# A change to a kernel

A Trainium2 kernel in Tile. Each change is traced through the code before it is run; then its result is given, and at the end why.

## The reference

~~~python
import jax, jax.numpy as jnp
from jax import lax
import numpy as np
D_MODEL = 1024
BATCH = 1
SEQ = 2048
DEPTH = 1
GRID_W = 64
HEAD_DIM = 64
A_HEADS = D_MODEL // (2 * HEAD_DIM)
A_KV_HEADS = A_HEADS // 4
A_WINDOW = 128
A_BLOCK = 128
B_HEADS = D_MODEL // (2 * HEAD_DIM)
B_KH_MAX = 8
B_KW = 16
D_FF = 4 * D_MODEL
EPS = 1e-6
A_WIDTH = A_HEADS * HEAD_DIM
A_KV_WIDTH = A_KV_HEADS * HEAD_DIM
B_WIDTH = B_HEADS * HEAD_DIM
IN_WIDTH = A_WIDTH + 2 * A_KV_WIDTH + 3 * B_WIDTH + 2 * D_MODEL
kernel_name = "hybrid_window_gqa_natten_gated_encoder"
def rms_norm(x, g):
    xf = x.astype(jnp.float32)
    var = jnp.mean(xf * xf, axis=-1, keepdims=True)
    return (xf * lax.rsqrt(var + EPS)).astype(x.dtype) * g
def alibi_slopes(n):
    return 2.0 ** (-8.0 * jnp.arange(1, n + 1, dtype=jnp.float32) / n)
def windowed_gqa(q, k, v, sink):
    b, s, _, d = q.shape
    nb = s // A_BLOCK
    grp = A_HEADS // A_KV_HEADS
    qb = q.reshape(b, nb, A_BLOCK, A_KV_HEADS, grp, d)
    pad = ((0, 0), (A_BLOCK, A_BLOCK), (0, 0), (0, 0))
    kp = jnp.pad(k, pad)
    vp = jnp.pad(v, pad)
    slopes = alibi_slopes(A_HEADS).reshape(A_KV_HEADS, grp)
    sink_f = sink.astype(jnp.float32).reshape(A_KV_HEADS, grp)
    scale = d ** -0.5
    def block(i):
        qi = qb[:, i]
        ki = lax.dynamic_slice_in_dim(kp, i * A_BLOCK, 3 * A_BLOCK, axis=1)
        vi = lax.dynamic_slice_in_dim(vp, i * A_BLOCK, 3 * A_BLOCK, axis=1)
        q_pos = i * A_BLOCK + jnp.arange(A_BLOCK)
        k_pos = (i - 1) * A_BLOCK + jnp.arange(3 * A_BLOCK)
        dist = jnp.abs(q_pos[:, None] - k_pos[None, :])
        valid = (dist <= A_WINDOW) & (k_pos[None, :] >= 0) & (k_pos[None, :] < s)
        sc = jnp.einsum('bqkgd,bskd->bkgqs', qi, ki).astype(jnp.float32) * scale
        sc = sc - slopes[:, :, None, None] * dist.astype(jnp.float32)
        sc = jnp.where(valid, sc, -jnp.inf)
        sink_col = jnp.broadcast_to(sink_f[None, :, :, None, None], sc.shape[:-1] + (1,))
        p = jax.nn.softmax(jnp.concatenate([sc, sink_col], axis=-1), axis=-1)[..., :-1]
        return jnp.einsum('bkgqs,bskd->bqkgd', p.astype(v.dtype), vi)
    out = lax.map(block, jnp.arange(nb))
    return jnp.moveaxis(out, 0, 1).reshape(b, s, A_WIDTH)
def neighborhood_attn(q, k, v, rpb):
    b, s, h, d = q.shape
    rows = s // GRID_W
    kh = min(B_KH_MAX, rows)
    qg = q.reshape(b, rows, GRID_W, h, d)
    kg = k.reshape(b, rows, GRID_W, h, d)
    vg = v.reshape(b, rows, GRID_W, h, d)
    cols = jnp.arange(GRID_W)
    col_start = jnp.clip(cols - B_KW // 2, 0, GRID_W - B_KW)
    col_idx = col_start[:, None] + jnp.arange(B_KW)[None, :]
    dc = col_idx - cols[:, None] + (B_KW - 1)
    rpb_f = rpb.astype(jnp.float32)
    scale = d ** -0.5
    def row(r):
        r0 = jnp.clip(r - kh // 2, 0, rows - kh)
        kr = lax.dynamic_slice_in_dim(kg, r0, kh, axis=1)
        vr = lax.dynamic_slice_in_dim(vg, r0, kh, axis=1)
        kn = kr[:, :, col_idx]
        vn = vr[:, :, col_idx]
        qr = lax.dynamic_index_in_dim(qg, r, axis=1, keepdims=False)
        sc = jnp.einsum('bchd,brckhd->bhcrk', qr, kn).astype(jnp.float32) * scale
        dr = r0 + jnp.arange(kh) - r + (B_KH_MAX - 1)
        bias = rpb_f[:, dr[:, None, None], dc[None, :, :]]
        sc = sc + jnp.transpose(bias, (0, 2, 1, 3))[None]
        p = jax.nn.softmax(sc.reshape(b, h, GRID_W, kh * B_KW), axis=-1)
        p = p.reshape(b, h, GRID_W, kh, B_KW).astype(v.dtype)
        return jnp.einsum('bhcrk,brckhd->bchd', p, vn)
    out = lax.map(row, jnp.arange(rows))
    return jnp.moveaxis(out, 0, 1).reshape(b, s, B_WIDTH)
def setup_inputs(seed: int = 0) -> dict:
    key = jax.random.key(seed)
    ks = jax.random.split(key, 14)
    f32 = jnp.float32
    def nrm(k, shape, scale):
        return jax.random.normal(k, shape, f32) * scale
    return {
        "x": nrm(ks[0], (BATCH, SEQ, D_MODEL), 1.0),
        "norm_mix": 1.0 + nrm(ks[1], (DEPTH, D_MODEL), 0.02),
        "w_in": nrm(ks[2], (DEPTH, D_MODEL, IN_WIDTH), D_MODEL ** -0.5),
        "b_gate": nrm(ks[3], (DEPTH, 2 * D_MODEL), 0.01),
        "sink": nrm(ks[4], (DEPTH, A_HEADS), 0.5),
        "rpb": nrm(ks[5], (DEPTH, B_HEADS, 2 * B_KH_MAX - 1, 2 * B_KW - 1), 0.1),
        "w_proj_a": nrm(ks[6], (DEPTH, A_WIDTH, D_MODEL), A_WIDTH ** -0.5),
        "w_proj_b": nrm(ks[7], (DEPTH, B_WIDTH, D_MODEL), B_WIDTH ** -0.5),
        "w_out": nrm(ks[8], (DEPTH, D_MODEL, D_MODEL), D_MODEL ** -0.5),
        "norm_mlp": 1.0 + nrm(ks[9], (DEPTH, D_MODEL), 0.02),
        "w_up": nrm(ks[10], (DEPTH, D_MODEL, D_FF), D_MODEL ** -0.5),
        "w_down": nrm(ks[11], (DEPTH, D_FF, D_MODEL), D_FF ** -0.5),
        "norm_final": 1.0 + nrm(ks[12], (D_MODEL,), 0.02),
    }
def reference(x, norm_mix, w_in, b_gate, sink, rpb, w_proj_a, w_proj_b, w_out,
              norm_mlp, w_up, w_down, norm_final):
    b, s, _ = x.shape
    sizes = [A_WIDTH, A_KV_WIDTH, A_KV_WIDTH, B_WIDTH, B_WIDTH, B_WIDTH, D_MODEL, D_MODEL]
    offsets = [int(o) for o in np.cumsum(sizes)[:-1]]
    for l in range(DEPTH):
        h = rms_norm(x, norm_mix[l])
        z = h @ w_in[l]
        q_a, k_a, v_a, q_b, k_b, v_b, g_a, g_b = jnp.split(z, offsets, axis=-1)
        y_a = windowed_gqa(q_a.reshape(b, s, A_HEADS, HEAD_DIM),
                           k_a.reshape(b, s, A_KV_HEADS, HEAD_DIM),
                           v_a.reshape(b, s, A_KV_HEADS, HEAD_DIM), sink[l])
        y_b = neighborhood_attn(q_b.reshape(b, s, B_HEADS, HEAD_DIM),
                                k_b.reshape(b, s, B_HEADS, HEAD_DIM),
                                v_b.reshape(b, s, B_HEADS, HEAD_DIM), rpb[l])
        gates = jax.nn.sigmoid((jnp.concatenate([g_a, g_b], axis=-1) + b_gate[l])
                               .astype(jnp.float32)).astype(x.dtype)
        merged = (gates[..., :D_MODEL] * (y_a @ w_proj_a[l])
                  + gates[..., D_MODEL:] * (y_b @ w_proj_b[l]))
        x = x + merged @ w_out[l]
        h2 = rms_norm(x, norm_mlp[l])
        x = x + jnp.square(jax.nn.relu(h2 @ w_up[l])) @ w_down[l]
    return rms_norm(x, norm_final)
_drawn_inputs = setup_inputs
def setup_inputs(seed=0):
    import zlib
    import numpy as np
    out = dict(_drawn_inputs(seed))
    spreads = {}
    factors = {'norm_mix': 8.0,
     'b_gate': 39.19,
     'sink': 8.0,
     'rpb': 6.998,
     'norm_mlp': 9.203,
     'norm_final': 8.252}
    for name, (base, spread) in spreads.items():
        noise = np.random.default_rng([zlib.crc32(name.encode()), seed]).standard_normal(out[name].shape)
        drawn = base * np.exp(spread * noise) if base else spread * noise
        out[name] = __import__('jax').numpy.asarray(drawn.astype(out[name].dtype))
    for name, factor in factors.items():
        out[name] = (out[name] * factor).astype(out[name].dtype)
    return out
~~~

## The kernel

This version passes the check below. Parts that the changes do not touch are left out, as marked.

~~~python
# ... lines 1 to 4 stand in the diff
from concourse.masks import make_identity
from concourse._compat import with_exitstack
F32 = mybir.dt.float32
F32R = mybir.dt.float32r
AF = mybir.ActivationFunctionType
ALU = mybir.AluOpType
PSUM = bass.MemoryType.PSUM
DRAM = bass.MemoryType.DRAM
D = 1024
S = 2048
HD = 64
AH = 8
BH = 8
FF = 4096
EPS = 1e-6
P = 128
KC = D // P
NB = 4
BT = 512
ROWS = 32
GW = 64
NEG = -1.0e30
O_QA, O_KA, O_VA, O_QB, O_KB, O_VB, O_GA, O_GB = 0, 512, 640, 768, 1280, 1792, 2304, 3328
B_R0 = [0, 4, 12, 20]
B_NR = [12, 16, 16, 12]
B_C0 = [0, 8, 24, 40]
B_W = [24, 32, 32, 24]
B_USE = [(0, 1), (0, 2), (0, 2), (1, 2), (1, 2), (2, 2), (2, 2), (3, 1)]
T_ROWS = 26
T_RO = 12
T_COFF = [8, 8, 8, 15]
T_W = [24, 32, 32, 24]
JT = [0, 1, 1, 2]
IT = [0, 1, 1, 2]
def bias_layout():
    off, at = {}, 0
    start = []
    for j in (0, 1, 3):
        start.append(at)
        for i in (0, 1, 3):
            off[(JT[j], IT[i])] = at - start[-1]
            at += B_NR[i] * B_W[j]
        start.append(at)
    return off, start, at
def host_constants():
    import numpy as np
# ... lines 51 to 54 left out
    off, start, total = bias_layout()
    mb = np.zeros((128, total), np.float32)
    at = 0
    for j in (0, 1, 3):
        for i in (0, 1, 3):
# ... lines 60 to 62 left out
            kc = B_C0[j] + np.arange(B_W[j])
            rs = np.clip(r - 4, 0, ROWS - 8)
            cs = np.clip(c - 8, 0, GW - 16)
            okr = (kr[None] >= rs[:, None]) & (kr[None] < rs[:, None] + 8)
            okc = (kc[None] >= cs[:, None]) & (kc[None] < cs[:, None] + 16)
            ok = okr[:, None, :, None] & okc[None, :, None, :]
            n = B_NR[i] * B_W[j]
            mb[:, at : at + n] = np.where(ok.reshape(128, n), np.float32(0), np.float32(NEG))
            at += n
    return da, mb
@with_exitstack
def encoder_layer(ctx, tc, x, norm_mix, w_in, b_gate, sink, rpb, w_pa, w_pb, w_out,
                  norm_mlp, w_up, w_down, norm_final, dist_a, mask_b, out):
    nc = tc.nc
    V, A, G, PE, SY = nc.vector, nc.scalar, nc.gpsimd, nc.tensor, nc.sync
    def pool(name, side=None, space=None, stack=None):
        kw = {"reuse_waits": "tile"} if space is not DRAM else {}
        if side:
            kw["side"] = side
        if space:
            kw["space"] = space
        return (stack or ctx).enter_context(tc.tile_pool(name=name, bufs=1, **kw))
    cp = pool("cp", side="left")
    wp = pool("wp", side="right")
    dp = pool("dp", space=DRAM)
    pp = pool("pp", space=PSUM)
    n_ps = [0]
    def psum(tag, bufs):
        n_ps[0] += 1
        return pp.tile([P, 512], F32, tag=tag, bufs=bufs, name=f"{tag}_{n_ps[0]}")
    n_t = [0]
    def T(pl, shape, dt, tag, bufs):
        n_t[0] += 1
        return pl.tile(shape, dt, tag=tag, bufs=bufs, name=f"{tag}_{n_t[0]}")
    ident = cp.tile([P, P], F32, name="ident")
    make_identity(nc, ident)
    g_mix = cp.tile([P, KC], F32, name="g_mix")
# ... lines 100 to 107 stand in the diff
    def bcast(ap1d, n):
        return bass.AP(ap1d.tensor, ap1d.offset, [[0, P], [1, n]])
    qs_a = [dp.tile([2, P, S], F32, name=f"qs_a{t}") for t in range(4)]
    qs_b = [dp.tile([2, P, S], F32, name=f"qs_b{t}") for t in range(4)]
# ... lines 112 to 118 stand in the diff
    x2d = [dp.tile([BT, D], F32, name=f"x2d{b}") for b in range(NB)]
    tabs = [dp.tile([BH, T_ROWS * w], F32, name=f"tab{n}") for n, w in enumerate((24, 32, 24))]
    pending = []
    def put(dst, src):
        pending.append((dst, src))
    def flush(keep=0):
        while len(pending) > keep:
            A.dma_start(*pending.pop(0))
# ... lines 127 to 139 stand in the diff
        return w[:, c : c + n]
    def mm3(ps, lh, ll, rh, rl, first, last):
        PE.matmul(ps, lh, rh, start=first, stop=False)
        PE.matmul(ps, lh, rl, start=False, stop=False)
        PE.matmul(ps, ll, rh, start=False, stop=last)
    def feature_tile(ps, hl, pages):
        hi, lo = pages
# ... lines 147 to 179 stand in the diff
                                   op0=ALU.mult, op1=ALU.subtract)
    def pages_of(pl, tag, bufs):
        return ([T(pl, [P, 4, BT], F32R, tag, bufs) for _ in range(2)],
                [T(pl, [P, 4, BT], F32R, tag, bufs) for _ in range(2)])
    s_h1 = ExitStack()
    s_h0 = ExitStack()
    s_x = ExitStack()
# ... lines 187 to 207 stand in the diff
            feature_tile(ps, hl, hp[b])
            th = T(wp, [P, BT], F32, "z", 2)
            tl = T(pl, [P, BT], F32, "el", 2)
            if tiled:
                pv = ps.rearrange("p (r j c) -> p j r c", r=8, j=4)
                hv, lv, hr, lr = (flipped(t) for t in (th, tl, th.bitcast(F32R), tl.bitcast(F32R)))
                A.copy(hr, pv)
                V.tensor_tensor(out=lr, in0=pv, in1=hv, op=ALU.subtract)
            else:
                A.activation(th.bitcast(F32R), ps, AF.Copy, scale=scale)
                V.scalar_tensor_tensor(out=tl.bitcast(F32R), in0=ps, scalar=scale, in1=th,
                                       op0=ALU.mult, op1=ALU.subtract)
            flush()
            for e in range(2):
                for z, t in enumerate((th, tl)):
                    put(dst[e, z * 64 : z * 64 + 64, b * BT : (b + 1) * BT], t[e * 64 : e * 64 + 64, :])
            yield
    def v_tile(pl, col, dst):
        hl = slice_of([(cols(w_in[0], col), KC)])
        yield
        for b in range(NB):
            ps = psum("mm", 3)
            feature_tile(ps, hl, hp[b])
            vt = T(wp, [P, BT], F32, "z", 2)
            A.copy(vt, ps)
            p2 = psum("mm", 3)
            for t in range(4):
                PE.transpose(p2[:, t * P : (t + 1) * P], vt[:, t * P : (t + 1) * P], ident)
            flush()
            v2 = T(pl, [P, 4, 2, 2, 64], F32, "v2", 1)
            p2v = p2.rearrange("p (t e d) -> p t e d", t=4, e=2)
            A.copy(v2[:, :, :, 0].bitcast(F32R), p2v)
            V.tensor_tensor(out=v2[:, :, :, 1].bitcast(F32R), in0=p2v, in1=v2[:, :, :, 0], op=ALU.subtract)
            put(dst[b * BT : (b + 1) * BT].rearrange("(t p) e d -> p t (e d)", p=P),
# ... lines 242 to 248 stand in the diff
        if b + 1 < NB:
            make_h(b + 1)
        for f in first:
            next(f, None)
    for f in first:
        next(f, None)
    flush()
    s_x.close()
    s_a = ExitStack()
    ap_ = pool("ap", side="left", stack=s_a)
    rp = rpb[0]
    for n, (w, lo_rel) in enumerate(((24, -8), (32, -8), (24, -15))):
        tb = T(ap_, [BH, T_ROWS, w], F32, "v2", 1)
        G.memset(tb, 0.0)
        ncol = min(w, 15 - lo_rel + 1)
        first = 15 + lo_rel
        SY.dma_start(tb[:, T_RO - 7 : T_RO + 8, 0:ncol], rp[:, :, first : first + ncol])
        SY.dma_start(tabs[n], tb.rearrange("h r w -> h (r w)"))
    dist = T(ap_, [P, 384], F32, "dist", 1)
    SY.dma_start(dist, dist_a)
    bias_a = [None] * 2
    def make_bias_a(g):
        t = T(ap_, [P, 4, 384], F32, "biasa", 1)
# ... lines 272 to 277 stand in the diff
        n = hi - lo
        base = (i - 1) * P
        q = T(ap_, [P, 4, P], F32R, "qa", 2)
        for t in range(2):
            SY.dma_start(q[:, 2 * t : 2 * t + 2, :].bitcast(F32),
                         qs_a[2 * g + t][:, :, i * P : (i + 1) * P].rearrange("e p t -> p e t"))
        ka = T(ap_, [P, 2, 384], F32R, "ka", 2)
        SY.dma_start(ka[:, 0, lo:hi].bitcast(F32), ks_a[g, :, base + lo : base + hi])
        SY.dma_start(ka[0:64, 1, lo:hi].bitcast(F32), ks_a[g, 64:128, base + lo : base + hi])
        SY.dma_start(ka[64:128, 1, lo:hi].bitcast(F32), ks_a[g, 0:64, base + lo : base + hi])
        v = T(ap_, [P, 3, P], F32R, "va", 3)
        SY.dma_start(v[:, c0:c1, :].bitcast(F32),
                     vs_a[base + lo : base + hi, g, :].rearrange("(c p) d -> p c d", p=P))
        s = T(ap_, [P, 4, 384], F32, "sa", 3)
        st = T(ap_, [P, 5, 4], F32, "sta", 4)
        mx, nm, sm, es, ri = (st[:, k, :] for k in range(5))
        for h in range(4):
            ps = psum("s", 2)
            PE.matmul(ps[:, :n], q[:, h, :], ka[:, 0, lo:hi], start=True, stop=False)
            PE.matmul(ps[:, :n], q[:, h, :], ka[:, 1, lo:hi], start=False, stop=True)
            V.tensor_tensor_reduce(out=s[:, h, lo:hi], in0=ps[:, :n], in1=bias_a[g][:, h, lo:hi], scale=1.0,
                                   scalar=sink_t[:, 4 * g + h : 4 * g + h + 1], op0=ALU.add, op1=ALU.max,
                                   accum_out=mx[:, h : h + 1])
        V.tensor_scalar(nm, mx, -1.0, None, ALU.mult)
        V.tensor_tensor(out=es, in0=sink_t[:, 4 * g : 4 * g + 4], in1=nm, op=ALU.add)
        A.activation(es, es, AF.Exp)
        for h in range(4):
            A.activation(s[:, h, lo:hi], s[:, h, lo:hi], AF.Exp, bias=nm[:, h : h + 1], accum_out=sm[:, h : h + 1])
        V.tensor_tensor(out=sm, in0=sm, in1=es, op=ALU.add)
        V.reciprocal(ri, sm)
        for h in range(4):
            G.tensor_scalar(s[:, h, lo:hi], s[:, h, lo:hi], ri[:, h : h + 1], 1.0, ALU.mult, ALU.mult)
        yield
        po = psum("av", 1)
        for c in range(c0, c1):
            pt = psum("pt", 2)
            for h in range(4):
                PE.transpose(pt[:, h * P : (h + 1) * P], s[:, h, c * P : (c + 1) * P], ident)
            ph = T(ap_, [P, 512], F32R, "ph", 3)
            pl = T(ap_, [P, 512], F32R, "pl", 3)
# ... lines 318 to 324 stand in the diff
        flush()
        put(y_a[g].rearrange("(h d) t -> d h t", d=64)[:, :, i * P : (i + 1) * P],
            t.rearrange("d (h q) -> d h q", h=4))
    def chain(gens):
        now = None
        for g in gens:
            next(g)
            if now is not None:
# ... lines 333 to 367 stand in the diff
        for b in blocks:
            ps = psum("mm", 3)
            feature_tile(ps, hl, hp[b])
            z = T(wp, [P, BT], F32, "z", 2)
# ... lines 372 to 381 stand in the diff
    boff, bstart, btotal = bias_layout()
    masks = T(bp, [P, btotal], F32, "masks", 1)
    SY.dma_start(masks, mask_b)
    jstart = {0: bstart[0], 1: bstart[2], 2: bstart[4]}
    jlen = {0: bstart[1] - bstart[0], 1: bstart[3] - bstart[2], 2: bstart[5] - bstart[4]}
    def make_bias_b(h, jt):
        j = (0, 1, 3)[jt]
        w = B_W[j]
        t = T(bp, [P, 1280], F32, "biasb", 2)
        for i in (0, 1, 3):
            n = B_NR[i] * w
            o = boff[(jt, IT[i])]
            first = h * T_ROWS * w + (B_R0[i] - 8 * i - 7 + T_RO) * w + (B_C0[j] - 16 * j - 15 + T_COFF[j])
            src = bass.AP(tabs[jt].tensor, tabs[jt].offset + first, [[w, 8], [1, 16], [1, n]])
            SY.dma_start(t[:, o : o + n], src)
        G.tensor_tensor(out=t[:, : jlen[jt]], in0=t[:, : jlen[jt]],
                        in1=masks[:, jstart[jt] : jstart[jt] + jlen[jt]], op=ALU.add)
        return t
    def load_k(h):
        k = T(bp, [P, S], F32R, "kb", 2)
        SY.dma_start(k.bitcast(F32), ks_b[h // 2][h % 2])
        return k
    def attn_b(h, j, k, bias):
        e, t = h % 2, h // 2
        w, jt = B_W[j], JT[j]
        kp = 4 * w
        q = T(bp, [P, 2, 4, P], F32R, "qb", 3)
        qv = qs_b[t][e].rearrange("p (i j t) -> p i j t", i=4, j=4)[:, :, j, :]
        SY.dma_start(q[:, 0].bitcast(F32), qv)
        SY.dma_start(q[0:64, 1].bitcast(F32), qv[64:128])
# ... lines 412 to 421 stand in the diff
        s = []
        for i in range(4):
            n = B_NR[i] * w
            ps = psum("s", 2)
            for z in range(2):
                PE.matmul(ps[:, :n], q[:, z, i, :], kv[:, B_R0[i] : B_R0[i] + B_NR[i], B_C0[j] : B_C0[j] + w],
                          start=z == 0, stop=z == 1)
            o = boff[(jt, IT[i])]
            si = T(bp, [P, 512], F32, "sb", 10)
            V.tensor_tensor_reduce(out=si[:, :n], in0=ps[:, :n], in1=bias[:, o : o + n], scale=1.0, scalar=-3.0e38,
                                   op0=ALU.add, op1=ALU.max, accum_out=mx[:, i : i + 1])
            s.append(si)
        V.tensor_scalar(nm, mx, -1.0, None, ALU.mult)
        for i in range(4):
            n = B_NR[i] * w
            A.activation(s[i][:, :n], s[i][:, :n], AF.Exp, bias=nm[:, i : i + 1], accum_out=sm[:, i : i + 1])
        V.reciprocal(ri, sm)
        for i in range(4):
            n = B_NR[i] * w
            G.tensor_scalar(s[i][:, :n], s[i][:, :n], ri[:, i : i + 1], 1.0, ALU.mult, ALU.mult)
        yield
        flush()
        po = psum("av", 1)
        first = True
        for pair in range(4):
            pt = psum("pt", 2)
            at, pieces = 0, []
            for c in (2 * pair, 2 * pair + 1):
                i0, ni = B_USE[c]
                for i in range(i0, i0 + ni):
                    rr = (4 * c - B_R0[i]) * w
                    PE.transpose(pt[:kp, at + (i - i0) * P : at + (i - i0 + 1) * P], s[i][:, rr : rr + kp], ident)
                pieces.append((c, i0, ni, at))
                at += ni * P
            ph = T(bp, [P, 512], F32R, "phb", 3)
            pl = T(bp, [P, 512], F32R, "plb", 3)
            A.copy(ph[:kp, :at], pt[:kp, :at])
            V.tensor_tensor(out=pl[:kp, :at], in0=pt[:kp, :at], in1=ph[:kp, :at].bitcast(F32), op=ALU.subtract)
            if pair == 0:
# ... lines 461 to 470 stand in the diff
        put(y_b[t].rearrange("(e d) (i j t) -> e d i j t", e=2, i=4, j=4)[e, :, :, j, :],
            y.rearrange("d (i t) -> d i t", i=4))
    def all_b():
        for h in range(BH):
            k = load_k(h)
            for j in range(4):
                if j != 2:
                    bias = make_bias_b(h, JT[j])
                u = attn_b(h, j, k, bias)
                next(u)
                yield u
    def ahead_of(units, n):
        ready = []
        for u in units:
            ready.append(u)
            if len(ready) > n:
# ... lines 487 to 518 stand in the diff
            l = T(pg_r, [P, 4, BT], F32R, "page", 4)
            for c in range(4):
                raw = T(p4, [P, BT], F32, "yraw", 2)
                src = (y_a[c // 2][(c % 2) * P : (c % 2 + 1) * P] if n == 0 else y_b[c])[:, b * BT : (b + 1) * BT]
                SY.dma_start(raw, src)
                hc, lc = h[:, c], l[:, c]
                if n == 1:
                    raw = flipped(raw)
                    hc, lc = (t.rearrange("p (r j c) -> p j r c", r=8, j=4) for t in (hc, lc))
                A.copy(hc, raw)
# ... lines 529 to 534 stand in the diff
            hl = slice_of([(cols(w_pa[0], f * P), 4), (cols(w_pb[0], f * P), 4)])
            parts = []
            for n in range(2):
                ps = psum("mm" if n == 0 else "s", 3 if n == 0 else 2)
                for c in range(4):
                    mm3(ps, hl[:, 0, 4 * n + c, :], hl[:, 1, 4 * n + c, :], yh[n][:, c], yl[n][:, c], c == 0, c == 3)
                g = T(wp if n else p4, [P, BT], F32, "z", 2)
                SY.dma_start(g, zg[b][0][n, f * P : (f + 1) * P, :])
                A.activation(g, g, AF.Sigmoid, bias=bg[:, 8 * n + f : 8 * n + f + 1])
                V.tensor_tensor(out=g, in0=ps, in1=g, op=ALU.mult)
                parts.append(g)
            G.tensor_tensor(out=parts[0], in0=parts[0], in1=parts[1], op=ALU.add)
            A.copy(mh[:, f], parts[0])
            V.tensor_tensor(out=ml[:, f], in0=parts[0], in1=mh[:, f].bitcast(F32), op=ALU.subtract)
# ... lines 549 to 591 stand in the diff
    old = None
    for m in range(2):
        acc = []
        for grp in range(NG):
            last = grp == NG - 1
            ats, wds = [], []
            if last and m == 0:
                nxt = x2_tiles(mp, "xin", 8, 2)
                normalised(mp, nxt)
            for f in range(grp * GF, (grp + 1) * GF):
# ... lines 602 to 610 stand in the diff
                    r = T(wp, [P, BT], F32, "z", 2)
                    A.activation(r, ps, AF.Relu)
                    V.tensor_tensor(out=r, in0=r, in1=r, op=ALU.mult)
                    A.copy(at[:, 0, b * BT : (b + 1) * BT], r)
                    G.tensor_tensor(out=at[:, 1, b * BT : (b + 1) * BT], in0=r,
                                    in1=at[:, 0, b * BT : (b + 1) * BT].bitcast(F32), op=ALU.subtract)
                ats.append(at)
                wds.append(wd)
# ... lines 619 to 625 stand in the diff
                    if b == 3:
# ... lines 627 to 633 stand in the diff
                    for n in range(GF):
# ... lines 635 to 641 stand in the diff
        "norm_mlp", "w_up", "w_down", "norm_final"]
_OUTS = [((1, 2048, 1024), "float32")]
def kernel(**inputs):
    import numpy as _np
    import concourse.bacc as _bacc
    import concourse.tile as _tile
    from concourse import mybir as _mybir
    from concourse.bass_utils import run_bass_kernel_spmd as _run
    nc = _bacc.Bacc("TRN2", target_bir_lowering=False, num_devices=1, dynamic_dma_scratch_size=1024)
    arrays, args = {}, []
    named = [(n, _np.ascontiguousarray(inputs[n])) for n in _INS]
    named += list(zip(("dist_a", "mask_b"), host_constants()))
    for name, a in named:
        arrays[f"in_{name}_dram"] = a
        args.append(nc.dram_tensor(f"in_{name}_dram", a.shape, _mybir.dt.from_np(a.dtype), kind="ExternalInput").ap())
    for i, (shape, dtype) in enumerate(_OUTS):
        dt = _mybir.dt.from_np(_np.dtype(dtype))
        args.append(nc.dram_tensor(f"out_{i}_dram", shape, dt, kind="ExternalOutput").ap())
    with _tile.TileContext(nc, schedule_with_timeline_sim=True) as tc:
        encoder_layer(tc, *args)
    r = _run(nc, [arrays], core_ids=[0])
    got = tuple(r.results[0][f"out_{i}_dram"] for i in range(len(_OUTS)))
    return got[0]
~~~

## The check

Each version is built for the chip and then run in the instruction-level simulator with its race detector on. The run must end, and the outputs must be finite and agree with the reference within bounds. A version can fail by a data race, a semaphore race, a deadlock, NaN or inf, wrong values, a read of memory that it has not written, or a refusal by the build. The simulator fills memory that was never written with NaN and refuses most reads of bytes that still belong to an earlier tile. Tile gives a tile its slot at its first write; tiles of one tag take their slots in the order in which the code first writes them, while other ready work may be reordered; a deadlock over slots is found when the kernel is built. The race detector takes semaphore waits and drains, with what follows from them, as order. Queue order serves between TensorE's matmuls and transposes, except in the row-tile case below; on another engine it does not order a compute instruction's write after an earlier compute instruction's read, whatever the distance. It also counts as data races, when nothing orders them, two engines on one PSUM bank and 32-partition quadrant, reads included; two matmuls from different row tiles of one tiling mode into one bank and quadrant; and two Pool instructions in which different Q7 cores both read or both write the same 16 partitions, the cores being counted from each operand's start partition. A wait on an engine's compute instruction covers its earlier compute instructions. Most reads of SBUF or PSUM bytes last written under another tensor's name are refused, padding included.

## Change 1, to the kernel above

~~~diff
--- before.py
+++ after.py
@@ -1,4 +1,4 @@
-from contextlib import ExitStack
+from contextlib import ExitStack, nullcontext
 import concourse.bass as bass
 import concourse.tile as tile
 from concourse import mybir
@@ -100,8 +100,11 @@
     g_mlp = cp.tile([P, KC], F32, name="g_mlp")
     bg = cp.tile([P, 16], F32, name="bg")
     sink_t = cp.tile([P, AH], F32, name="sink_t")
-    half = cp.tile([P, 1], F32, name="half")
-    G.memset(half, -0.5)
+    power = cp.tile([P, 1], F32, name="power")
+    G.memset(power, -0.5)
+    warm = cp.tile([P, 1], F32, name="warm")
+    G.memset(warm, 1.0)
+    A.activation(warm, warm, AF.Square)
     def flipped(t):
         (step, n), _ = t.ap
         return bass.AP(t.tensor, t.offset + P - 1, [[step, n], [P, 4], [-16, 8], [-1, 16]])
@@ -112,7 +115,7 @@
     ks_a = dp.tile([2, P, S], F32, name="ks_a")
     ks_b = [dp.tile([2, P, S], F32, name=f"ks_b{t}") for t in range(4)]
     vs_a = dp.tile([S, 2, P], F32, name="vs_a")
-    vs_b = [dp.tile([S, 2, P], F32, name=f"vs_b{t}") for t in range(4)]
+    vs_b = dp.tile([S, BH, P], F32, name="vs_b")
     zg = [[dp.tile([2, D, BT], F32, name=f"zg{b}")] for b in range(NB)]
     y_a = [dp.tile([256, S], F32, name=f"y_a{g}") for g in range(2)]
     y_b = [dp.tile([P, S], F32, name=f"y_b{t}") for t in range(4)]
@@ -127,13 +130,13 @@
     def split_weights(raw, hl):
         A.copy(hl[:, 0], raw)
         G.tensor_tensor(out=hl[:, 1], in0=raw, in1=hl[:, 0].bitcast(F32), op=ALU.subtract)
-    def slice_of(parts):
+    def slice_of(parts, pl=wp):
         raw = T(wp, [P, KC, P], F32, "raw", 2)
         at = 0
         for ap, n in parts:
             SY.dma_start(raw[:, at : at + n, :], ap.rearrange("(k p) f -> p k f", p=P))
             at += n
-        hl = T(wp, [P, 2, KC, P], F32R, "whl", 2)
+        hl = T(pl, [P, 2, KC, P], F32R, "whl", 2 if pl is wp else 1)
         split_weights(raw, hl)
         return hl
     def cols(w, c, n=P):
@@ -147,33 +150,29 @@
         for k in range(KC):
             mm3(ps, hl[:, 0, k, :], hl[:, 1, k, :], hi[k // 4][:, k % 4, :], lo[k // 4][:, k % 4, :],
                 k == 0, k == KC - 1)
+    last_dma = [None]
     def load_tile(pl, tag, bufs, rows):
-        halves = []
+        t = T(pl, [P, D], F32, tag, bufs)
+        last_dma[0] = SY.dma_start(t, rows).ins
+        return t
+    def rstd_of(pl, t):
+        st = T(pl, [P, 4], F32, "st", 4)
+        junk = T(pl, [P, 512], F32, "junk", 1)
         for n in range(2):
-            t = T(pl, [P, BT], F32, tag, bufs)
-            SY.dma_start(t, rows[:, n * BT : (n + 1) * BT])
-            halves.append(t)
-        return halves
-    def rstd_of(pl, halves):
-        st = T(pl, [P, 4], F32, "st", 4)
-        for n, t in enumerate(halves):
-            junk = T(pl, [P, BT], F32, "junk", 1)
-            A.activation(junk, t, AF.Square, accum_out=st[:, n : n + 1])
-        G.tensor_tensor(out=st[:, 2:3], in0=st[:, 0:1], in1=st[:, 1:2], op=ALU.add)
-        G.tensor_scalar(st[:, 2:3], st[:, 2:3], 1.0 / D, EPS, ALU.mult, ALU.add)
-        G.tensor_tensor(out=st[:, 3:4], in0=st[:, 2:3], in1=half, op=ALU.pow)
-        return st[:, 3:4]
+            A.activation(junk, t[:, n * 512 : (n + 1) * 512], AF.Square, accum_out=st[:, n : n + 1])
+        r = st[:, 2 : 3]
+        V.scalar_tensor_tensor(out=r, in0=st[:, 0:1], scalar=D * EPS, in1=st[:, 1:2], op0=ALU.add, op1=ALU.add)
+        G.tensor_tensor(out=r, in0=r, in1=power, op=ALU.pow)
+        return r
     def normalised(pl, tiles):
-        for halves in tiles:
-            r = rstd_of(pl, halves)
-            for t in halves:
-                V.tensor_scalar(t, t, r, None, ALU.mult)
-    def transposed(tiles, gain, pages, tag, bufs):
+        for t in tiles:
+            V.tensor_scalar(t, t, rstd_of(pl, t), float(D) ** 0.5, ALU.mult, ALU.mult)
+    def transposed(tiles, gain, pages, banks):
         hi, lo = pages
         for k in range(KC):
-            ps = psum(tag, bufs)
+            ps = psum(*banks[k % len(banks)])
             for t in range(4):
-                PE.transpose(ps[:, t * P : (t + 1) * P], tiles[t][k // 4][:, (k % 4) * P : (k % 4 + 1) * P], ident)
+                PE.transpose(ps[:, t * P : (t + 1) * P], tiles[t][:, k * P : (k + 1) * P], ident)
             h, l = hi[k // 4][:, k % 4, :], lo[k // 4][:, k % 4, :]
             A.activation(h, ps, AF.Copy, scale=gain[:, k : k + 1])
             V.scalar_tensor_tensor(out=l, in0=ps, scalar=gain[:, k : k + 1], in1=h.bitcast(F32),
@@ -187,21 +186,22 @@
     h1 = pool("h1", side="left", stack=s_h1)
     h0 = pool("h0", side="left", stack=s_h0)
     xp = pool("xp", side="left", stack=s_x)
-    with nc.allow_non_contiguous_dma(reason="small per-feature vectors"):
-        A.dma_start(g_mix, norm_mix[0].rearrange("(k p) -> p k", p=P))
-        A.dma_start(g_mlp, norm_mlp[0].rearrange("(k p) -> p k", p=P))
-        A.dma_start(bg, b_gate[0].rearrange("(k p) -> p k", p=P))
-    A.dma_start(sink_t, bcast(sink[0], AH))
     xf = x[0]
     hp = []
     def make_h(b):
         pg = pages_of(h1 if b else h0, "hT", 12 if b else 4)
-        tiles = [load_tile(xp, "xin", 16, xf[b * BT + t * P : b * BT + (t + 1) * P]) for t in range(4)]
+        tiles = [load_tile(xp, "xin", 8, xf[b * BT + t * P : b * BT + (t + 1) * P]) for t in range(4)]
+        if b == 0:
+            with tc.issue_after(last_dma[0]), nc.allow_non_contiguous_dma(reason="small per-feature vectors"):
+                SY.dma_start(g_mix, norm_mix[0].rearrange("(k p) -> p k", p=P))
+                SY.dma_start(g_mlp, norm_mlp[0].rearrange("(k p) -> p k", p=P))
+                SY.dma_start(bg, b_gate[0].rearrange("(k p) -> p k", p=P))
+                SY.dma_start(sink_t, bcast(sink[0], AH))
         normalised(xp, tiles)
-        transposed(tiles, g_mix, pg, "pt", 2)
+        transposed(tiles, g_mix, pg, (("pt", 2), ("s", 2), ("pt", 2), ("s", 2), ("av", 1)))
         hp.append(pg)
-    def qk_tile(pl, col, dst, scale, tiled=False):
-        hl = slice_of([(cols(w_in[0], col), KC)])
+    def qk_tile(pl, col, dst, scale, tiled=False, whl=wp):
+        hl = slice_of([(cols(w_in[0], col), KC)], whl)
         yield
         for b in range(NB):
             ps = psum("mm", 3)
@@ -242,7 +242,7 @@
                 v2.rearrange("p t e z d -> p t (e z d)"))
             yield
     make_h(0)
-    first = [qk_tile(xp, O_KA, ks_a, 1.0), v_tile(xp, O_VA, vs_a)]
+    first = [qk_tile(xp, O_KA, ks_a, 1.0), v_tile(xp, O_VA, vs_a), qk_tile(xp, O_QA, qs_a[0], 0.125, whl=xp)]
     for f in first:
         next(f)
     for b in range(NB):
@@ -272,6 +272,7 @@
         for h in range(4):
             G.tensor_scalar(t[:, h], dist, 2.0 ** -(4 * g + h + 1), 1.0, ALU.mult, ALU.mult)
         bias_a[g] = t
+    done = []
     def attn_a(g, i):
         c0, c1 = (1 if i == 0 else 0), (2 if i == 15 else 3)
         lo, hi = c0 * P, c1 * P
@@ -318,7 +319,8 @@
             A.copy(ph, pt)
             V.tensor_tensor(out=pl, in0=pt, in1=ph.bitcast(F32), op=ALU.subtract)
             PE.matmul(po, v[:, c, :], ph, start=c == c0, stop=False)
-            PE.matmul(po, v[:, c, :], pl, start=False, stop=c == c1 - 1)
+            last = PE.matmul(po, v[:, c, :], pl, start=False, stop=c == c1 - 1).ins
+        done.append(last)
         t = T(ap_, [64, 512], F32, "ya", 2)
         A.copy(t, po[64:128, :])
         V.tensor_tensor(out=t, in0=po[0:64, :], in1=t, op=ALU.add)
@@ -333,35 +335,41 @@
                 yield from now
             now = g
         yield from now
-    def drive(units, filler, share, ahead=1):
+    def drive(units, ahead=1):
         live = []
-        for n, u in enumerate(units):
+        for u in units:
             next(u)
             live.append(u)
             if len(live) > ahead:
                 next(live.pop(0), None)
-            for _ in range(share(n)):
-                next(filler, None)
         for u in live:
             next(u, None)
-    def all_a():
-        for g in range(2):
-            make_bias_a(g)
-            for i in range(16):
-                yield attn_a(g, i)
-    flush()
-    for _ in chain([qk_tile(ap_, O_QA, qs_a[0], 0.125), qk_tile(ap_, O_QA + P, qs_a[1], 0.125)]):
+    def paced(filler, pieces, total, rest, lag):
+        for n in pieces:
+            at = n * 32 // (total - rest) - lag if n < total - rest else 31
+            with tc.issue_after(done[at]) if at >= 0 else nullcontext():
+                next(filler, None)
+    def units_a(g):
+        make_bias_a(g)
+        for i in range(16):
+            yield attn_a(g, i)
+    for _ in chain([qk_tile(ap_, O_QA + P, qs_a[1], 0.125)]):
         pass
     flush()
     dense = [qk_tile(ap_, O_QA + 2 * P, qs_a[2], 0.125), qk_tile(ap_, O_QA + 3 * P, qs_a[3], 0.125)]
     for t in range(4):
         dense.append(qk_tile(ap_, O_QB + t * P, qs_b[t], 1.0, tiled=True))
         dense.append(qk_tile(ap_, O_KB + t * P, ks_b[t], 0.125))
-        dense.append(v_tile(ap_, O_VB + t * P, vs_b[t]))
     fill = chain(dense)
-    drive(all_a(), fill, lambda n: 2 if n % 4 != 3 else 1)
-    for _ in fill:
-        pass
+    drive(units_a(0))
+    paced(fill, range(8), 40, 0, 3)
+    flush()
+    drive(units_a(1))
+    last_a = done[-1]
+    paced(fill, range(8, 40), 40, 0, 3)
+    del done[:]
+    flush()
+    s_a.close()
     def gate_tile(f, blocks):
         hl = slice_of([(cols(w_in[0], O_GA + f * P), KC)])
         yield
@@ -372,10 +380,33 @@
             A.copy(z, ps)
             A.dma_start(zg[b][0][f // 8, (f % 8) * P : (f % 8 + 1) * P, :], z)
             yield
-    for _ in chain(gate_tile(f, (0,)) for f in range(16)):
+    gates_0 = chain(gate_tile(f, (0,)) for f in range(16))
+    s_v = ExitStack()
+    vp = pool("vp", side="left", stack=s_v)
+    with tc.issue_after(last_a):
+        for _ in range(4):
+            next(gates_0)
+    hl = T(vp, [P, 2, KC, BT], F32R, "whl", 1)
+    for half in range(2):
+        raw = T(vp, [P, 4, BT], F32, "raw", 2)
+        SY.dma_start(raw, w_in[0][half * BT : half * BT + BT, O_VB : O_VB + BT].rearrange("(k p) f -> p k f", p=P))
+        split_weights(raw, hl[:, :, 4 * half : 4 * half + 4])
+    for tok in range(0, S, P):
+        ps = psum("mm", 3)
+        hi, lo = hp[tok // BT]
+        at = slice(tok % BT, tok % BT + P)
+        for k in range(KC):
+            mm3(ps, hi[k // 4][:, k % 4, at], lo[k // 4][:, k % 4, at], hl[:, 0, k, :], hl[:, 1, k, :], k == 0, k == KC - 1)
+        v2 = T(vp, [P, BH, 2, 64], F32, "v2", 2)
+        pv = ps.rearrange("p (e d) -> p e d", e=BH)
+        A.copy(v2[:, :, 0].bitcast(F32R), pv)
+        V.tensor_tensor(out=v2[:, :, 1].bitcast(F32R), in0=pv, in1=v2[:, :, 0], op=ALU.subtract)
+        flush()
+        put(vs_b[tok : tok + P], v2.rearrange("p e z d -> p e (z d)"))
+    flush()
+    s_v.close()
+    for _ in gates_0:
         pass
-    flush()
-    s_a.close()
     s_h0.close()
     s_b = ExitStack()
     bp = pool("bp", side="left", stack=s_b)
@@ -412,10 +443,10 @@
         SY.dma_start(q[64:128, 1].bitcast(F32), qv[0:64])
         yield
         v = T(bp, [P, 8, P], F32R, "vb", 2)
-        vsrc = vs_b[t].rearrange("(c r w) e d -> c r w e d", r=4, w=GW)
+        vsrc = vs_b.rearrange("(c r w) e d -> c r w e d", r=4, w=GW)
         for r in range(4):
             SY.dma_start(v[r * w : (r + 1) * w].bitcast(F32),
-                         vsrc[:, r, B_C0[j] : B_C0[j] + w, e, :].rearrange("c w d -> w c d"))
+                         vsrc[:, r, B_C0[j] : B_C0[j] + w, h, :].rearrange("c w d -> w c d"))
         st = T(bp, [P, 4, 4], F32, "stb", 4)
         mx, nm, sm, ri = (st[:, n, :] for n in range(4))
         kv = k.rearrange("p (r c) -> p r c", c=GW)
@@ -461,10 +492,11 @@
                 pieces.reverse()
             for c, i0, ni, o in pieces:
                 for z, src in enumerate((ph, pl)):
-                    PE.matmul(po[:, i0 * P : (i0 + ni) * P], v[:kp, c, :],
+                    last = PE.matmul(po[:, i0 * P : (i0 + ni) * P], v[:kp, c, :],
                               src[:kp, o : o + ni * P], start=first, stop=(c == 7 and z == 1),
-                              skip_group_check=True)
+                              skip_group_check=True).ins
                     first = False
+        done.append(last)
         y = T(bp, [64, BT], F32, "yb", 2)
         A.copy(y, po[64:128, :])
         V.tensor_tensor(out=y, in0=po[0:64, :], in1=y, op=ALU.add)
@@ -487,32 +519,13 @@
                 yield ready.pop(0)
         yield from ready
     fill = chain(gate_tile(f, (1, 2, 3)) for f in range(16))
-    for _ in range(2):
-        next(fill)
-    drive(ahead_of(all_b(), 1), fill, lambda n: 2 if n % 3 == 0 else 1)
+    drive(ahead_of(all_b(), 1))
     flush()
     s_b.close()
     pg_r = pool("pg_r", side="right")
     s_4 = ExitStack()
     p4 = pool("p4", side="right", stack=s_4)
-    for _ in fill:
-        pass
-    s_h1.close()
-    h2e = pool("h2e", side="left")
-    s_wo = ExitStack()
-    pwo = pool("pwo", side="left", stack=s_wo)
-    wo = []
-    def load_wo(n):
-        raw = T(wp, [P, KC, P], F32, "raw", 2)
-        rv = raw.rearrange("p k f -> p (k f)")
-        SY.dma_start(rv, w_out[0][n * P : (n + 1) * P, :])
-        hl = T(pwo, [P, 2, D], F32R, "wo", 8)
-        A.copy(hl[:, 0], rv)
-        V.tensor_tensor(out=hl[:, 1], in0=rv, in1=hl[:, 0].bitcast(F32), op=ALU.subtract)
-        wo.append(hl)
-    def x2_tiles(pl, tag, bufs, b):
-        return [load_tile(pl, tag, bufs, x2d[b][t * P : (t + 1) * P]) for t in range(4)]
-    for b in range(NB):
+    def load_y(b):
         yh, yl = [], []
         for n in range(2):
             h = T(pg_r, [P, 4, BT], F32R, "page", 4)
@@ -529,6 +542,25 @@
                 V.tensor_tensor(out=lc, in0=raw, in1=hc.bitcast(F32), op=ALU.subtract)
             yh.append(h)
             yl.append(l)
+        return yh, yl
+    first_y = load_y(0)
+    paced(fill, range(48), 48, 5, 4)
+    s_h1.close()
+    h2e = pool("h2e", side="left")
+    s_wo = ExitStack()
+    pwo = pool("pwo", side="left", stack=s_wo)
+    wo = []
+    def load_wo(n):
+        rv = T(p4, [P, D], F32, "xr", 5)
+        SY.dma_start(rv, w_out[0][n * P : (n + 1) * P, :])
+        hl = T(pwo, [P, 2, D], F32R, "wo", 8)
+        A.copy(hl[:, 0], rv)
+        V.tensor_tensor(out=hl[:, 1], in0=rv, in1=hl[:, 0].bitcast(F32), op=ALU.subtract)
+        wo.append(hl)
+    def x2_tiles(pl, tag, bufs, b):
+        return [load_tile(pl, tag, bufs, x2d[b][t * P : (t + 1) * P]) for t in range(4)]
+    for b in range(NB):
+        yh, yl = first_y if b == 0 else load_y(b)
         mh = T(p4, [P, KC, BT], F32R, "mh", 1)
         ml = T(p4, [P, KC, BT], F32R, "ml", 1)
         for f in range(8):
@@ -549,43 +581,45 @@
             if b == 0:
                 load_wo(f)
         if b == NB - 1:
-            tiles = x2_tiles(p4, "xr", 10, 1)
+            tiles = x2_tiles(p4, "xr", 5, 1)
             normalised(p4, tiles)
             h2_second = pages_of(pg_r, "page", 4)
-            transposed(tiles, g_mlp, h2_second, "av", 1)
+            transposed(tiles, g_mlp, h2_second, (("av", 1),))
         tiles = []
         for t in range(4):
             row0 = b * BT + t * P
-            halves = load_tile(p4, "xr", 10, xf[row0 : row0 + P])
+            xt = load_tile(p4, "xr", 5, xf[row0 : row0 + P])
             for c in range(2):
-                xt = halves[c]
+                xc = xt[:, c * BT : (c + 1) * BT]
                 ps = psum("pt", 2)
                 for k in range(KC):
                     mm3(ps, mh[:, k, t * P : (t + 1) * P], ml[:, k, t * P : (t + 1) * P],
                         wo[k][:, 0, c * BT : (c + 1) * BT], wo[k][:, 1, c * BT : (c + 1) * BT], k == 0, k == KC - 1)
-                V.tensor_tensor(out=xt, in0=ps, in1=xt, op=ALU.add)
-                flush()
-                put(x2d[b][t * P : (t + 1) * P, c * BT : (c + 1) * BT], xt)
-            tiles.append(halves)
+                V.tensor_tensor(out=xc, in0=ps, in1=xc, op=ALU.add)
+            flush()
+            put(x2d[b][t * P : (t + 1) * P], xt)
+            tiles.append(xt)
         if b == 0:
             h2_first = pages_of(h2e, "h2e", 4)
             flush()
             normalised(p4, tiles)
-            transposed(tiles, g_mlp, h2_first, "av", 1)
+            transposed(tiles, g_mlp, h2_first, (("av", 1),))
     flush()
     s_4.close()
     s_wo.close()
     mp = pool("mp", side="left")
     gf = mp.tile([P, D], F32, name="gf")
     SY.dma_start(gf, bcast(norm_final, D))
+    G.tensor_scalar(gf, gf, float(D) ** 0.5, 1.0, ALU.mult, ALU.mult)
     def finish(m, acc):
         for t in range(8):
             r = rstd_of(mp, acc[t])
+            row0 = (8 * m + t) * P
             for c in range(2):
-                V.scalar_tensor_tensor(out=acc[t][c], in0=acc[t][c], scalar=r,
+                half = acc[t][:, c * BT : (c + 1) * BT]
+                V.scalar_tensor_tensor(out=half, in0=half, scalar=r,
                                        in1=gf[:, c * BT : (c + 1) * BT], op0=ALU.mult, op1=ALU.mult)
-                row0 = (8 * m + t) * P
-                SY.dma_start(out[0, row0 : row0 + P, c * BT : (c + 1) * BT], acc[t][c])
+                SY.dma_start(out[0, row0 : row0 + P, c * BT : (c + 1) * BT], half)
     GF = 2
     NG = FF // P // GF
     pages = [h2_first, h2_second]
@@ -602,9 +636,9 @@
                 hl = slice_of([(cols(w_up[0], f * P), KC)])
                 raw = T(mp, [P, D], F32, "rawd", 2)
                 SY.dma_start(raw, w_down[0][f * P : (f + 1) * P, :])
-                wd = T(mp, [P, 2, D], F32R, "wd", 4)
+                wd = T(mp, [P, 2, D], F32R, "wd", 3)
                 split_weights(raw, wd)
-                at = T(mp, [P, 2, 2 * BT], F32R, "at", 4)
+                at = T(mp, [P, 2, 2 * BT], F32R, "at", 3)
                 for b in range(2):
                     ps = psum("mm", 3)
                     feature_tile(ps, hl, pages[b])
@@ -619,7 +653,7 @@
             if grp == 0:
                 if old is not None:
                     finish(0, old)
-                acc = x2_tiles(mp, "acc", 17, 2 * m) + x2_tiles(mp, "acc", 17, 2 * m + 1)
+                acc = x2_tiles(mp, "acc", 8, 2 * m) + x2_tiles(mp, "acc", 8, 2 * m + 1)
             if last and m == 0:
                 pages = []
                 for b in (2, 3):
@@ -627,7 +661,7 @@
                         nxt = x2_tiles(mp, "xin", 8, 3)
                         normalised(mp, nxt)
                     pages.append(pages_of(h2e, "h2e", 4) if b == 2 else pages_of(pg_r, "page", 4))
-                    transposed(nxt, g_mlp, pages[-1], "av", 1)
+                    transposed(nxt, g_mlp, pages[-1], (("mm", 3),))
             for t in range(8):
                 for c in range(2):
                     ps = psum("s" if c else "pt", 2)
@@ -635,7 +669,8 @@
                         mm3(ps, ats[n][:, 0, t * P : (t + 1) * P], ats[n][:, 1, t * P : (t + 1) * P],
                             wds[n][:, 0, c * BT : (c + 1) * BT], wds[n][:, 1, c * BT : (c + 1) * BT],
                             n == 0, n == GF - 1)
-                    V.tensor_tensor(out=acc[t][c], in0=ps, in1=acc[t][c], op=ALU.add)
+                    half = acc[t][:, c * BT : (c + 1) * BT]
+                    V.tensor_tensor(out=half, in0=ps, in1=half, op=ALU.add)
         old = acc
     finish(1, acc)
 _INS = ["x", "norm_mix", "w_in", "b_gate", "sink", "rpb", "w_proj_a", "w_proj_b", "w_out",
~~~

### Trace

1. Hunks in order.
 - Import of `nullcontext`. `half` becomes `power`, and `warm` is added.
 - `vs_b` becomes one DRAM tile [S, 8, P].
 - `slice_of` gains a pool argument, with "whl" bufs 1 outside `wp`.
 - `load_tile` gives one [P, D] tile. `rstd_of` and `normalised` move the factor D, and `transposed` takes a list of banks.
 - The small vectors load on SY under `issue_after`. `first` gains a third tile with its weights in `xp`.
 - `done` collects matmuls. `drive` loses its filler, and `paced` issues filler later.
 - V of branch B gets its own pool `vp`. `s_a.close()` moves earlier.
 - `attn_b` reads `vs_b` by head. Gates for blocks 1-3 follow `load_y(0)`. `load_wo` takes tag "xr", now 5 bufs.
 - In the MLP, "wd" and "at" drop to 3, "acc" becomes 8 and "xin" holds full rows.

2. Does the norm keep its value? `r = (s0 + D*EPS + s1)`, then `pow` with -0.5, gives (D(var+eps))^-0.5. `normalised` multiplies by `float(D) ** 0.5`, and `finish` uses `gf` already scaled by 32. Both restore rstd. `power` is [P,1], as is `r`. Columns 0 and 1 of `st` are written by the two Square accumulations before the Vector op reads them. No operand is in PSUM, which GpSimd cannot access. `junk` is written twice on ScalarE and never read. The value is right.

3. `warm`: Pool writes it, ScalarE squares it in place, and nobody reads it afterwards. `g_mix` and `sink_t` are DMA'd before `transposed` is traced, so tracked dependencies cover them. `last_dma[0]` is the fourth load, set before the `with`.

4. PSUM in `make_h`: banks cycle pt, s, pt, s, av, pt, s, pt. The tags total mm 3 + s 2 + pt 2 + av 1 = 8 banks, as before.

5. Slots for three interleaved tiles in the x phase.
 - "z" (2): KA0 z1, VA0 z2, QA0 z3. z3 needs z1, whose puts are flushed by `v_tile`'s `flush()`.
 - KA1 z4 needs z2, released after its transposes. VA1 z5 needs z3, whose puts KA1's `flush()` issued.
 - "el" (2): KA0, QA0, KA1, QA1. KA1 reuses KA0 (flushed at VA0), and QA1 reuses QA0 (flushed at KA1).
 - "whl": two in `wp`, the third in `xp`.
 The rotation holds to b = 3, and `flush()` stands before `s_x.close()`.

6. Space in the x phase: h1 96, h0 32, xin 32, junk 2, el 4, v2 4, whl 8, wp 28 = 206 KiB plus under 1. The passing A phase adds up to about 221 KiB (128 + 28 + about 64 + 0.7), so this is far below what the build already takes.

7. Is every query tile written before use? `qs_a[0]` comes from `first` and `qs_a[1]` from the one-tile chain, then `flush()`. Units g=0 read only those two. `paced(fill, range(8), ...)` makes 8 yields, exactly the four blocks each of `qs_a[2]` and `qs_a[3]`. `flush()` follows, then `units_a(1)`. The 32 remaining pieces are the 8 tiles of QB and KB. After the 40th yield the last generator has no work left, so a suspended chain loses nothing.

8. Indices into `done`. First call: n = 0..7 gives at = -3,-3,-2,-1,0,1,1,2 with 16 entries. Second: n = 8 gives 3 and n = 39 gives 28, with 32 entries. After `del done[:]`, B adds 8*4 = 32. For n < 43, n = 42 gives 27, and n >= 43 gives 31. All are in range. Could an edge close a cycle? Each edge points to a matmul traced earlier. The filler's tags (mm, z, el, raw, whl) differ from the attention's (s, av, pt and the `ap_` tiles), so code order stays a valid schedule.

9. V of branch B. Each half loads 512 rows of `w_in`, k = 4, into `hl[:, :, 4*half : 4*half+4]`, so `hl[:, 0]` is [P,4,512] like `raw`. For tok = 0, `hp[0]` columns 0:128; for tok = 640, `hp[1]` columns 128:256; for tok = 1920, `hp[3]` columns 384:512. The matmul has lhsT [128 features, 128 tokens] and rhs [128, 512], giving [token, feature] in one bank. The three products are hi·hi, hi·lo and lo·hi. Head e owns columns 64e..64e+63, which is `O_VB + 64e`. `v2` stores (z d) per head, and `attn_b` reads `h` in the full tile where it read `e` in `vs_b[t]`; h = 2t + e, so this is the same data. Both halves are written as F32R.

10. Lifetime there: v2 has 2 bufs. Iteration n writes v2, then flushes n-1's put, so n+2 finds n's slot issued at n+1. A closing `flush()` precedes `s_v.close()`. `vp` is 32 + 16 + 8 = 56 KiB, less than `ap`. `h0` stays open until all 16 gate tiles of block 0 finish, and four `next` calls leave g4's weights in `wp`, untouched by `vp`. Stack order is last in, first out.

11. Moving the gates behind `load_y(0)`: y pages take 4 of 4 "page" slots, and "yraw" rotates by 2. `y_b` is complete because of the `flush()` after `drive`. The gates use `wp` and h1, and h1 closes only after the 48 pieces. p4's size (yraw 4, z 4, mh/ml 32, xr 20, junk 2) has not grown: xr was 10 × 2 KiB.

12. "xr" with 5: for b = 0, four row tiles live until `transposed`, with `flush()` before `normalised` overwrites them. The DMA read before that write is a tracked dependency. The tight spot is b = 3, where `x2_tiles` wants four while b = 2's last tile still awaits its put: 4 + 1 = 5 fits. The next load needs a slot freed by the transposes, or by that put. The put depends only on its own tile's add, so neither can wait for ever. `x2d[1]` was fully flushed during b = 2.

13. MLP slots: "at" and "wd" 3. A group holds 2, and the next group's second tile needs the first group's, whose last reader is the t = 7 loop traced earlier. "acc" 8: `finish(0, old)` reads the old eight before the new eight load. "xin" 8 holds blocks 2 and 3. Bytes: xin +16, acc -2, wd -8, at -8, so the total falls. `(("mm", 3),)` shares the tag with `feature_tile` calls already traced.

14. Weighing: no fault was found. The riskiest new access is the head-indexed read of the merged `vs_b`, closed by `put(vs_b[tok : tok + P], ...)` with the final `flush()`. Next is the five-slot "xr" at b = 3, closed by the count in step 12. The remaining doubt is how the scheduler treats the `issue_after` edges with tight slots. The forecast is that the version passes.

Verdict before the run: it passes the check (chance of passing: 87 in 100).

### Result

The version passed the check.

## Why change 1 passed

A near version produced NaN or inf:

~~~text
NonfiniteError: qs_a2_82 has 32768 nan elements, 100%
~~~

From that version to this one:

~~~diff
--- before.py
+++ after.py
@@ -345,18 +345,13 @@
         for u in live:
             next(u, None)
-    def paced(filler, total, rest, lag):
-        for n in range(total):
+    def paced(filler, pieces, total, rest, lag):
+        for n in pieces:
             at = n * 32 // (total - rest) - lag if n < total - rest else 31
             with tc.issue_after(done[at]) if at >= 0 else nullcontext():
                 next(filler, None)
-        for _ in filler:
-            pass
-        del done[:]
-    def all_a():
-        for g in range(2):
-            make_bias_a(g)
-            for i in range(16):
-                yield attn_a(g, i)
-    flush()
+    def units_a(g):
+        make_bias_a(g)
+        for i in range(16):
+            yield attn_a(g, i)
     for _ in chain([qk_tile(ap_, O_QA + P, qs_a[1], 0.125)]):
         pass
@@ -367,7 +362,11 @@
         dense.append(qk_tile(ap_, O_KB + t * P, ks_b[t], 0.125))
     fill = chain(dense)
-    drive(all_a())
+    drive(units_a(0))
+    paced(fill, range(8), 40, 0, 3)
+    flush()
+    drive(units_a(1))
     last_a = done[-1]
-    paced(fill, 36, 2, 4)
+    paced(fill, range(8, 40), 40, 0, 3)
+    del done[:]
     flush()
     s_a.close()
@@ -546,5 +545,5 @@
         return yh, yl
     first_y = load_y(0)
-    paced(fill, 48, 6, 4)
+    paced(fill, range(48), 48, 5, 4)
     s_h1.close()
     h2e = pool("h2e", side="left")
@@ -553,6 +552,5 @@
     wo = []
     def load_wo(n):
-        raw = T(wp, [P, KC, P], F32, "raw", 2)
-        rv = raw.rearrange("p k f -> p (k f)")
+        rv = T(p4, [P, D], F32, "xr", 5)
         SY.dma_start(rv, w_out[0][n * P : (n + 1) * P, :])
         hl = T(pwo, [P, 2, D], F32R, "wo", 8)
~~~

The easiest place to break is the order between the projections that fill the query tensors and the attention units that read them. `attn_a` loads `qs_a[2 * g + t]`, so g = 0 needs `qs_a[0]` and `qs_a[1]`, and g = 1 needs `qs_a[2]` and `qs_a[3]`. `qs_a[0]` comes from `first` and `qs_a[1]` from the one-tile chain, followed by `flush()`. The other two lead `dense`, so they are written only when `fill` is advanced.

In `chain`, each query tile gives four yields, one per block. `paced(fill, range(8), 40, 0, 3)` therefore finishes exactly those two tiles. The `flush()` after it issues the last queued puts, and only then does `drive(units_a(1))` trace its loads.

The near version ran `drive(all_a())` over both groups before any `next(fill)`. Its g = 1 loads were therefore traced before any write of `qs_a[2]`. The message names `qs_a2_82`, all NaN, with 32768 elements: one unit's load of 2 × 128 × 128 from `qs_a[2]`.

The rule comes from the check: never-written memory holds NaN. The code supplies the rest: a write traced after the read cannot feed it. The split into `units_a(g)` is what prevents this.

The trace in hindsight. The forecast was right. Step 7 decided it: it asks whether every query tile is written before use, counts eight yields for `qs_a[2]` and `qs_a[3]`, and notes the `flush()` before `units_a(1)`. That is the order the near version lacked, though step 14 ranks a different access as the riskiest. Recounted: `done` indices -3 to 2, then 3 to 28, then at most 27 before the fixed 31; 40 yields from ten tiles. The pass settles step 14's open doubt, the `issue_after` edges with tight slots, for the build and the simulator only; the chip was not run. No step rested on left-out lines.

To carry over. When filler work that was interleaved with consumers is moved behind them, list for each consumer group the tensors it reads and count the generator steps, plus the final flush of queued puts, that must come before its first load.
